# A change to a kernel

A Trainium2 kernel in Tile. Each change is traced through the code before it is run; then its result is given, and at the end why.

## The inputs

From the reference program:

~~~python
D_MODEL = 1024
BATCH = 1
SEQ = 128
DEPTH = 1
DEC_BATCH = 1
DEC_SEQ = 512
PAST_LEN = 256
GRID_W = 64
POS_BASE = 10000.0
EPS = 1e-6
HG_HEADS = 4
HG_DK = 128
HG_DV = 128
HG_WIDTH = HG_HEADS * HG_DV
HG_CHUNK = 16
SG_GROUPS = 4
SG_WIDTH = 512
SG_GROUP_DIM = SG_WIDTH // SG_GROUPS
SG_CHUNK = 128
POOL_WINDOWS = (2, 4, 8, 16)
POOL_WIDTH = 512
POOL_GROUP_DIM = POOL_WIDTH // len(POOL_WINDOWS)
N_BRANCH = 3
IN_COLS = 5 * HG_WIDTH + 2 * SG_WIDTH + POOL_WIDTH + N_BRANCH * D_MODEL
D_FF = 2816
CONV_WIDTH = 3
N_MOD = 6
kernel_name = "hybrid_hgrn2_sgmlp_pool_diffusion_step"
_drawn_inputs = setup_inputs
def setup_inputs(seed: int = 0) -> dict:
    key = jax.random.key(seed)
    ks = jax.random.split(key, 32)
    f32 = jnp.float32
    nrm = lambda k, shape, s: jax.random.normal(k, shape, f32) * s
    D = D_MODEL
    return {
        'x_prompt': nrm(ks[0], (BATCH, SEQ, D), 1.0),
        'x_sample': nrm(ks[1], (DEC_BATCH, DEC_SEQ, D), 1.0),
        'c': nrm(ks[2], (DEC_BATCH, D), 1.0),
        'state_hgrn': nrm(ks[3], (DEC_BATCH, DEPTH, 2, HG_HEADS, HG_DK, HG_DV), 0.5),
        'c_ctx': nrm(ks[4], (D,), 1.0),
        'norm_mix': 1.0 + nrm(ks[5], (DEPTH, D), 0.05),
        'norm_ffn': 1.0 + nrm(ks[6], (DEPTH, D), 0.05),
        'w_ada': nrm(ks[7], (DEPTH, D, N_MOD * D), 0.5 * D ** -0.5),
        'b_ada': nrm(ks[8], (DEPTH, N_MOD * D), 0.02),
        'w_in': nrm(ks[9], (DEPTH, D, IN_COLS), D ** -0.5),
        'lb_logits': nrm(ks[10], (DEPTH, 2, HG_WIDTH), 0.5),
        'hg_norm': 1.0 + nrm(ks[11], (DEPTH, HG_DV), 0.05),
        'w_branch_hg': nrm(ks[12], (DEPTH, HG_WIDTH, D), HG_WIDTH ** -0.5),
        'w_branch_sg': nrm(ks[13], (DEPTH, SG_WIDTH, D), SG_WIDTH ** -0.5),
        'w_branch_pool': nrm(ks[14], (DEPTH, POOL_WIDTH, D), POOL_WIDTH ** -0.5),
        'w_out': nrm(ks[15], (DEPTH, D, D), D ** -0.5),
        'sg_norm': 1.0 + nrm(ks[16], (DEPTH, SG_WIDTH), 0.05),
        'sg_w': nrm(ks[17], (DEPTH, SG_GROUPS, SG_CHUNK, SG_CHUNK), SG_CHUNK ** -0.5),
        'sg_b': 1.0 + nrm(ks[18], (DEPTH, SG_GROUPS, SG_CHUNK), 0.1),
        'pool_w': nrm(ks[19], (DEPTH, len(POOL_WINDOWS), POOL_GROUP_DIM, POOL_GROUP_DIM), POOL_GROUP_DIM ** -0.5),
        'pool_scale': 1.0 + nrm(ks[20], (DEPTH, POOL_WIDTH), 0.1),
        'ffn_up': nrm(ks[21], (DEPTH, D, 2 * D_FF), D ** -0.5),
        'ffn_conv_w': nrm(ks[22], (DEPTH, CONV_WIDTH, 2 * D_FF), CONV_WIDTH ** -0.5),
        'ffn_conv_b': nrm(ks[23], (DEPTH, 2 * D_FF), 0.02),
        'ffn_down': nrm(ks[24], (DEPTH, D_FF, D), D_FF ** -0.5),
        'final_norm': 1.0 + nrm(ks[25], (D,), 0.05),
    }
def setup_inputs(seed=0):
    import zlib
    import numpy as np
    out = dict(_drawn_inputs(seed))
    spreads = {}
    factors = {'state_hgrn': 25.202,
     'norm_ffn': 4.078,
     'hg_norm': 8.0,
     'sg_norm': 8.0,
     'sg_b': 5.271,
     'pool_scale': 4.014,
     'ffn_conv_b': 8.0}
    for name, (base, spread) in spreads.items():
        noise = np.random.default_rng([zlib.crc32(name.encode()), seed]).standard_normal(out[name].shape)
        drawn = base * np.exp(spread * noise) if base else spread * noise
        out[name] = __import__('jax').numpy.asarray(drawn.astype(out[name].dtype))
    for name, factor in factors.items():
        out[name] = (out[name] * factor).astype(out[name].dtype)
    return out
~~~

## The kernel

This version passes the check below. Parts that the changes do not touch are left out, as marked.

~~~python
from contextlib import ExitStack
import numpy as np
import concourse.bass as bass
import concourse.tile as tile
from concourse import mybir
from concourse._compat import with_exitstack
F32 = mybir.dt.float32
F32R = mybir.dt.float32r
I32 = mybir.dt.int32
AF = mybir.ActivationFunctionType
ALU = mybir.AluOpType
PSUM = bass.MemoryType.PSUM
P = 128
D = 1024
KD = D // P
TS, TP = 512, 128
T = TS + TP
NT = T // P
HALF = T // 2
GAP = 4
TF = T + GAP
H = TF // 2
DFF = 2816
NFF = DFF // P
HK = KD // 2
WBUFS = 9
NH = 4
# ... lines 28 to 31 left out
OFF_Q, OFF_FF, OFF_FB, OFF_ZI, OFF_ZG, OFF_ZU, OFF_ZV, OFF_ZP, OFF_GATE = (
# ... lines 33 to 36 left out
for _n, _w in (("c", 16), ("norm_mix", 8), ("norm_ffn", 8), ("hg_norm", 1), ("sg_norm", 4),
# ... lines 38 to 41 left out
def level_view(t, lo, n, m):
    a = t[:]
    return bass.AP(a.tensor, a.offset + lo, [list(a.ap[0]), [2 * m, n // (2 * m)], [m + T, 2], [1, m]])
def sibling_view(t, first, step, x, n, m):
    a = t[:]
    return bass.AP(a.tensor, a.offset + first, [list(a.ap[0]), [2, n // (2 * m)], [step, 2], [0, m]])
@with_exitstack
def block_kernel(ctx: ExitStack, tc, x_prompt, x_sample, state, w_ada, w_in, w_bhg, w_bsg,
                 w_bpool, w_out, ffn_up, ffn_down, final_norm, sg_b, params, sg_wT, pool_w,
# ... lines 51 to 53 left out
    ctx.enter_context(tc.manual_schedule(engines={mybir.EngineType.PE}))
    def pool(stack, name, bufs=1, space=None, side="left"):
        kw = {"side": side}
        if space is not None:
            kw = {"space": space}
        return stack.enter_context(tc.tile_pool(name=name, bufs=bufs, reuse_waits="tile", **kw))
    keep = pool(ctx, "keep")
    small = pool(ctx, "small", bufs=4)
    wpool = pool(ctx, "wpool")
    mpool = pool(ctx, "mpool")
    h1st = ExitStack()
    hpool = pool(h1st, "hpool")
    dram = ctx.enter_context(tc.tile_pool(name="dram", bufs=1, space=bass.MemoryType.DRAM))
# ... lines 67 to 76 stand in the diff
    rowsr = spool.tile([16, 2, 512], F32R, name="rowsr")
    rtabr, rselr = rowsr[:, 0, :], rowsr[:, 1, :].rearrange("p (i t) -> p i t", i=4)
    ctab = spool.tile([P, 512], F32, name="ctab")
    pk = keep.tile([P, NPK], F32, name="pk")
    ident = keep.tile([P, P], F32, name="ident")
    def par(name, i=0, n=1):
        a = PK[name][0] + i
        return pk[:, a:a + n]
    negh, lbe, lbr = (keep.tile([P, 8], F32, name=n) for n in ("negh", "lbe", "lbr"))
    nc.gpsimd.memset(negh[:], -0.5)
    nc.scalar.activation(lbe[:], negh[:], AF.Sigmoid)
    def rsqrt_mean(out, ss, n, eps=EPS):
        nc.gpsimd.tensor_scalar(out, ss, 1.0 / n, eps, op0=ALU.mult, op1=ALU.add)
        nc.gpsimd.tensor_tensor(out, out, negh[:, :ss.shape[-1]], op=ALU.pow)
    def split(hi, lo, src):
        nc.scalar.activation(hi, src, AF.Copy)
        nc.vector.tensor_tensor(lo, src, hi.bitcast(F32), op=ALU.subtract)
    def wraw(parts, nk, pl=None, bufs=4):
        raw = (pl or wpool).tile([P, 1024], F32, tag="raw", name="raw", bufs=bufs)
        n = sum(src.shape[-1] for _, src in parts)
        dst = raw[:, 0:nk * n].rearrange("p (a b) -> p a b", a=nk)
        for c0, src in parts:
            nc.sync.dma_start(dst[:, :, c0:c0 + src.shape[-1]], src)
        return dst
    def wpair(raw):
        nk, n = raw.shape[1:]
        return tuple(wpool.tile([P, 1024], F32R, tag="w", name=name, bufs=WBUFS)[:, 0:nk * n]
                     .rearrange("p (a b) -> p a b", a=nk) for name in ("wh", "wl"))
    def wsplit(raw):
# ... lines 106 to 111 stand in the diff
        return (w, ((n * 512, 512),), 2 * q, 2)
    def unit_parts(u):
        w, spans, k0, nk = u
        at, parts = 0, []
        for c0, n in spans:
# ... lines 117 to 129 stand in the diff
            + [rows_unit(w_out, n, q) for n in range(2) for q in range(4)]
            + [rows_unit(ffn_down, n, q) for n in range(2) for q in range(NFF // 2)])
    planned, fetched = iter(plan), []
    def fetch(n):
        while len(fetched) < n:
            u = next(planned, None)
            if u is None:
                return
            fetched.append((u, wsplit(wraw(unit_parts(u), u[3]))))
    def unit(u, ahead=2):
        fetch(1)
        got, ws = fetched.pop(0)
        assert got[1:] == u[1:] and got[0] is u[0]
        fetch(ahead)
        return ws
    def mm3(out, ws, xs, first, last, more=False):
        (wh, wl), (xh, xl) = ws, xs
        nc.tensor.matmul(out, lhsT=wh, rhs=xh, start=first, stop=False, skip_group_check=more)
        nc.tensor.matmul(out, lhsT=wh, rhs=xl, start=False, stop=False, skip_group_check=more)
        nc.tensor.matmul(out, lhsT=wl, rhs=xh, start=False, stop=last, skip_group_check=more)
    now, due = [0], []
    def later(n, fn):
        at = now[0] + n
        i = sum(d <= at for d, _ in due)
        due.insert(i, (at, fn))
    def tick():
        now[0] += 1
        while due and due[0][0] <= now[0]:
            due.pop(0)[1]()
    def drain():
        while due:
            due.pop(0)[1]()
    def features(ps, ws, xs, spans, nk=KD):
        for i, (a, b) in spans:
            for k in range(nk):
                mm3(ps[:, i, 0:b - a], ws(k) if callable(ws) else tuple(w[:, k, :] for w in ws),
                    tuple(x[:, k, a:b] for x in xs), k == 0, k == nk - 1)
                if k % 2 == 1:
                    tick()
    def tokens(w, n, xs, tile_, done, ahead=True):
        ws = [unit(rows_unit(w, n, q), 0) for q in range(4)]
        for i in range(NT):
            ps = tile_()
            for k in range(KD):
                mm3(ps, tuple(t[:, k, i * P:(i + 1) * P] for t in xs), tuple(w[:, k % 2, :] for w in ws[k // 2]),
                    k == 0, k == KD - 1)
                if k == KD - 1:
                    done(i, ps)
                if k % 2 == 1:
                    if i == NT - 1 and ahead:
                        fetch(min(k // 2 + 1, 3))
                    tick()
# ... lines 182 to 204 left out
    cs = keep.tile([P, KD, 32], F32, name="cs")
    nc.gpsimd.memset(cs[:], 0.0)
    def ada(raw, k0, ps, mixed=True):
        nk, n = raw.shape[1:]
        for k in range(nk):
            w = raw[:, k, :].rearrange("p (a g c) -> p g a c" if mixed else "p (g a c) -> p g a c", g=4, c=32)
            for g in range(4):
                tile_ = slice(32 * g, 32 * g + 32)
                nc.tensor.matmul(ps[tile_, 0:n // 4], lhsT=cs[:, k0 + k, :], rhs=w[:, g], start=(k0 + k == 0),
                                 stop=(k0 + k == KD - 1), tile_position=(0, 32 * g))
    sc1, sh1, sc2, sh2 = (keep.tile([P, KD, 2], F32, name=n) for n in ("sc1", "sh1", "sc2", "sh2"))
# ... lines 216 to 222 left out
    def set_shift(sh, base, j, t):
        n = t.shape[1]
        nc.vector.tensor_tensor(sh[:, j:j + n, :], t, wide(par("b_ada", base * KD + j, n)), op=ALU.add)
    def set_scale(sc, base, gain, j, t):
        n = t.shape[1]
        jj = base * KD + j
        nc.vector.tensor_tensor(sc[:, j:j + n, :], t, wide(b1[:, jj:jj + n]), op=ALU.add)
        nc.vector.tensor_tensor(sc[:, j:j + n, :], sc[:, j:j + n, :], wide(par(gain, j, n)), op=ALU.mult)
    gscr = dram.tile([2, 2, D], F32, name="gscr")
    def load_gate(pl, n):
        g = pl.tile([P, 2, D], F32, tag="gbc", name="gbc", bufs=1)
        a = gscr[:]
        nc.sync.dma_start(g[:], bass.AP(a.tensor, a.offset + n * 2 * D, [[0, P], [D, 2], [1, D]]))
        return g
# ... lines 237 to 254 stand in the diff
        nc.vector.tensor_tensor(xts[i][:, 512:], xts[i][:, 512:], ctab[:], op=ALU.add)
    def factor(i):
        ss = small.tile([P, 1], F32, name="ss")
        nc.scalar.activation(junk[:], xts[i][:], AF.Square, accum_out=ss[:])
        rs[i] = small.tile([P, 1], F32, name="rs")
        rsqrt_mean(rs[i][:], ss[:], D)
    def scaled(i):
        xns[i] = spool.tile([P, D], F32, tag="xn", name="xn", bufs=3)
        nc.vector.tensor_scalar(xns[i][:], xts[i][:], rs[i][:], None, op0=ALU.mult)
    def transpose1(i):
        pts[i] = [psA.tile([P, 4, P], F32, tag="zv", name="pt", bufs=6) for hf in range(2)]
        for k in range(KD):
            nc.tensor.transpose(pts[i][k // 4][:, k % 4, :], xns[i][:, k * P:(k + 1) * P], ident[:])
    def transposed1(i, halves=(0, 1)):
        for hf in halves:
            copy = (nc.scalar.copy, nc.vector.tensor_copy)[hf]
            copy(xnT[:, hf * 4:hf * 4 + 4, i * P:(i + 1) * P], pts[i][hf][:])
    def conditioning():
        csig = keep.tile([P, 16], F32, name="csig")
        nc.scalar.activation(csig[:], par("c", 0, 16), AF.Sigmoid)
        nc.vector.tensor_tensor(cs[:, :, 0:2], par("c", 0, 16).rearrange("p (k v) -> p k v", v=2),
                                csig[:].rearrange("p (k v) -> p k v", v=2), op=ALU.mult)
        nc.vector.tensor_scalar(b1[:], par("b_ada", 0, 48), 1.0, None, op0=ALU.add)
    def mod1():
        for k in range(KD):
            ps = psB.tile([P, 64], F32, tag="ada", name="ps_ada", bufs=2)
            for half in range(2):
                ada(araw.pop(0), 4 * half, ps)
# ... lines 283 to 288 left out
                yield
    mods = mod1()
    with tc.manual_schedule(engines={mybir.EngineType.Activation, mybir.EngineType.DVE, mybir.EngineType.Pool}):
        nc.scalar.activation(rowsr[:], rows_[:], AF.Copy)
        pps = [psA.tile([P, 512], F32, tag="zv", name="pp", bufs=6) for i in range(4)]
# ... lines 294 to 322 left out
        ws = wh, wl
# ... lines 324 to 331 left out
    zv_ps = {i: psA.tile([P, 512], F32, tag="zv", name=f"zv{i}", bufs=6) for i in range(5)}
    for k in range(KD):
        if k % 2 == 0 and k:
            ws = wsplit(wzv[k // 2])
        if k + 3 < KD:
            load_mod(k + 3)
        if k % 2 == 0 and k + 2 < KD:
            load_zv(k // 2 + 1)
        if k == KD - 2:
# ... lines 341 to 343 left out
        for i in range(NT):
            tok = slice(i * P, (i + 1) * P)
            if k:
                mm3(zv_ps[i][:], tuple(x[:, k, tok] for x in hx), tuple(w[:, k % 2, :] for w in ws), False, k == KD - 1)
            elif i == 0:
                for x, w in ((0, 0), (0, 1), (1, 0)):
                    for r in range(NT):
                        nc.tensor.matmul(zv_ps[r][:], lhsT=hx[x][:, k, r * P:(r + 1) * P], rhs=ws[w][:, k % 2, :],
                                         start=(x + w == 0), stop=False)
            if i == 1:
                next(mods, None)
                next(mods, None)
    lb = keep.tile([P, 8], F32, name="lb")
    lb1 = keep.tile([P, 8], F32, name="lb1")
    tc.keep_in_program_order(nc.vector.tensor_tensor(lbe[:], par("lb", 0, 8), par("lb", 0, 8), op=ALU.subtract))
    nc.gpsimd.memset(lbr[:], float(np.e))
    nc.gpsimd.tensor_tensor(lbe[:], lbr[:], lbe[:], op=ALU.pow)
    nc.vector.reciprocal(lbr[:], lbe[:])
    nc.vector.tensor_tensor(lbe[:], lbe[:], lbr[:], op=ALU.mult)
    nc.vector.tensor_tensor(lb[:], lbe[:], lbe[:], op=ALU.subtract)
    nc.vector.tensor_scalar(lb1[:], lb[:], -1.0, 1.0, op0=ALU.mult, op1=ALU.add)
    for i in range(NT):
        nc.scalar.activation(vsg[:, i, :], zv_ps[i][:], AF.Gelu_apprx_tanh)
        ss = small.tile([P, 1], F32, name="ss")
        nc.scalar.activation(junk[:, :512], vsg[:, i, :], AF.Square, accum_out=ss[:])
        rs = small.tile([P, 1], F32, name="rs")
# ... lines 370 to 443 stand in the diff
            s = s2
            m *= 2
# ... lines 446 to 484 stand in the diff
                fetch_ada(3)
                if k == KD - 1:
                    if m in (2, 5):
                        ada_gate(m // 3, ps)
                    elif m == 3:
                        set_shift(sh2, 3, 0, per_feature(ps, KD))
                    else:
                        set_scale(sc2, 4, "norm_ffn", 0, per_feature(ps, KD))
# ... lines 493 to 507 stand in the diff
    oh = (og.tile([P, NH, T], F32R, name="ohgh"), og.tile([P, NH, T], F32R, name="ohgl"))
    hzst = ExitStack()
    hz = pool(hzst, "hz", side="right")
    hst = ExitStack()
    hp = pool(hst, "hp", side="right")
# ... lines 513 to 520 stand in the diff
        q = hz.tile([P, T], F32, tag="q", name="q", bufs=1)
        tot = hz.tile([P, 2, T], F32, tag="tot", name="tot", bufs=2)
        xk = hz.tile([P, 2, T], F32, tag="xk", name="xk", bufs=2)
        gz = hz.tile([P, T], F32, tag="gz", name="gz", bufs=2)
        def sig():
            return hz.tile([P, T], F32, tag="sig", name="sig", bufs=2)
        def forget(ps, d):
            at = slice(d * NH + h, d * NH + h + 1)
            for to, sign, bias in ((tot[:, 1 - d, :], 1.0, lb[:, at]), (xk[:, d, :], -1.0, 0.0)):
                sg = sig()
                nc.scalar.activation(halves(sg[:]), ps[:, :, 0:HALF], AF.Sigmoid, scale=sign)
                nc.scalar.activation(to, sg[:], AF.Identity, scale=lb1[:, at], bias=bias)
        def silu(ps, dst, scale):
            sg = sig()
            nc.scalar.activation(halves(sg[:]), ps[:, :, 0:HALF], AF.Sigmoid)
            nc.vector.scalar_tensor_tensor(halves(dst[:]), ps[:, :, 0:HALF], scale, halves(sg[:]),
                                           op0=ALU.mult, op1=ALU.mult)
        silu(z_cols(OFF_Q + h * P), q, float(P) ** -0.5)
        forget(z_cols(OFF_FF + h * P), 0)
        forget(z_cols(OFF_FB + h * P), 1)
        silu(z_cols(OFF_ZG + h * P), gz, 1.0)
        return q, tot, xk, gz
    def head(h, q, tot, xk, gz):
# ... lines 544 to 549 left out
        nc.vector.tensor_tensor(xq[:], tot[:], q[:].rearrange("p (a t) -> p a t", a=1).to_broadcast([P, 2, T]),
                                op=ALU.mult)
        kd = hp.tile([P, T], F32, tag="kd", name="kd", bufs=2)
        nc.vector.tensor_tensor(kd[:], xk[:, 0, :], xk[:, 1, :], op=ALU.add)
        def scores(ck, rhs):
            px = aux_tile("scores")
            for i in range(NT):
                nc.tensor.matmul(px[:, i, :], lhsT=ck[:, i * P:(i + 1) * P], rhs=rhs(i), start=True, stop=True)
            return px
        at = hp.tile([P, NT, P], F32, tag="at", name="at")
        yield 3
        px = scores(kd, lambda i: q[:, i * P:(i + 1) * P])
# ... lines 562 to 564 left out
        for n, m in enumerate(LEVELS):
# ... lines 566 to 570 left out
            px = scores(ck, lambda i: level_view(xq, i * P, P, m))
# ... lines 572 to 577 left out
            ev, od = (bass.AP(a.tensor, a.offset + o, [list(a.ap[0]), [2, 2 * x]]) for o in (0, 1))
# ... lines 579 to 582 left out
        for d, chunks in enumerate(((0, 1, 2, 4), (1, 2, 3, 4))):
            px = aux_tile("kt")
# ... lines 585 to 619 left out
        nc.vector.tensor_tensor(o[:], po[:, 0:NT, :],
                                rs[:].rearrange("p (i a) -> p i a", a=1).to_broadcast([P, NT, P]), op=ALU.mult)
        yield 6
        pt = aux_tile("ot")
        for i in range(NT):
            nc.tensor.transpose(pt[:, i, :], o[:, i, :], ident[:])
        og_ = hp.tile([P, T], F32, tag="kd", name="og_", bufs=2)
        nc.vector.scalar_tensor_tensor(og_[:].rearrange("p (i t) -> p i t", i=NT), pt[:, 0:NT, :],
                                       par("hg_norm"), gz[:].rearrange("p (i t) -> p i t", i=NT),
                                       op0=ALU.mult, op1=ALU.mult)
        split(oh[0][:, h, :], oh[1][:, h, :], og_[:])
    ready = []
    LEVEL_TICKS = (3, 3, 3, 3, 2, 2, 2)
    def all_heads():
        for h in range(NH):
            while len(ready) <= h:
                yield 1
            yield from head(h, *ready[h])
    steps = all_heads()
    def step():
        n = next(steps, None)
        if n is not None:
            later(n, step)
    step()
    for h in range(NH):
        ready.append(head_inputs(h))
    gates = []
    for tag in ("tot", "xk"):
        g = hz.tile([P, 2, T], F32, tag=tag, name="hgate2", bufs=2)
        gates += [g[:, 0, :], g[:, 1, :]]
    gates += [hz.tile([P, T], F32, tag=tag, name="hgate", bufs=b)[:]
              for tag, b in (("gz", 2), ("sig", 2), ("sig", 2), ("q", 1))]
    mst = ExitStack()
    for n, (what, j) in enumerate(HG_ORDER):
        if n == 6:
            drain()
            hst.close()
# ... lines 657 to 665 stand in the diff
    h1st.close()
    bst = ExitStack()
    bp = pool(bst, "bp")
    hfp = pool(bst, "hfp")
    b12st = ExitStack()
    b12p = pool(b12st, "b12p")
    gst = ExitStack()
    gp = pool(gst, "gp", side="right")
    gate = load_gate(gp, 0)
    x2 = mpool.tile([P, NT, D], F32, tag="m", name="x2")
    nc.sync.dma_start(x2[:, 0:4, :], xscr[:].rearrange("(i p) d -> p i d", p=P))
    nc.sync.dma_start(x2[:, 4, :], x_prompt[0])
    x2scr = dram.tile([P, NT, D], F32, name="x2scr")
    def quarter(pl, name):
        return tuple(pl.tile([P, HK, H], F32R, tag="bf", name=name + part, bufs=6) for part in "hl")
    b11, b21, b22 = (quarter(bp, name) for name in ("b11", "b21", "b22"))
    b12 = tuple(b12p.tile([P, HK, H], F32R, name="b12" + part) for part in "hl")
    h2 = hfp.tile([P, KD, TF], F32, tag="hf", name="h2")
    nc.vector.memset(h2[:, :, TS:TS + GAP], 0.0)
    for t in b12 + b22:
        nc.vector.memset(t[:, :, TS - H:TS - H + GAP].bitcast(F32), 0.0)
    nconv = keep.tile([P, 3 * NFF], F32, name="nconv")
    nc.vector.tensor_scalar(nconv[:], par("conv_w", 3 * NFF, 3 * NFF), -1.0, None, op0=ALU.mult)
    def residual(i, n, ps, t):
        sl = slice(n * 512, (n + 1) * 512)
        nc.vector.tensor_tensor(t, ps, gate[:, i // 4, sl], op=ALU.mult)
        nc.vector.tensor_tensor(x2[:, i, sl], x2[:, i, sl], t, op=ALU.add)
    def at_token(i):
        return i * P + (GAP if i == 4 else 0)
    first_half = keep.tile([P, 2, NT], F32, name="first_half")
    def squares(i, n, sq, r):
# ... lines 697 to 699 left out
        if n == 0:
            nc.gpsimd.tensor_scalar(fh, ss[:], 1.0 / D, EPS, op0=ALU.mult, op1=ALU.add)
# ... lines 702 to 705 left out
    def project(i, n, ps):
        residual(i, n, ps, hz.tile([P, T], F32, tag="gz", name="rt", bufs=2)[:, 0:512])
# ... lines 708 to 724 left out
        if i == 2:
            raws[2, 0] = up_raw(2, 0)
# ... lines 727 to 730 left out
    def transposed(i):
        pt = [up_tile().rearrange("p (k t) -> p k t", k=HK) for hf in range(2)]
        for k in range(KD):
            nc.tensor.transpose(pt[k // HK][:, k % HK, :], xns[i][:, k * P:(k + 1) * P], ident[:])
# ... lines 735 to 737 left out
        for c, op in ((sc2, ALU.mult), (sh2, ALU.add)):
            nc.vector.tensor_tensor(x[:, 0:HK, :], pt[0] if op == ALU.mult else x[:, 0:HK, :],
                                    c[:, 0:HK, vv:vv + 1].to_broadcast([P, HK, P]), op=op)
        for k in range(HK, KD):
            nc.scalar.activation(x[:, k, :], pt[1][:, k - HK, :], AF.Identity, bias=sh2[:, k, vv:vv + 1],
                                 scale=sc2[:, k, vv:vv + 1])
            if k == 5:
                yield
        parts = []
        if t0 < H:
            c = slice(t0, min(t1, H))
            parts += [(b, c, h2[:, k:k + HK, c]) for k, b in ((0, b11), (HK, b21))]
        if t1 > H:
            c = slice(max(t0, H), t1)
            parts += [(b, slice(c.start - H, c.stop - H), h2[:, k:k + HK, c]) for k, b in ((0, b12), (HK, b22))]
        for (hi, lo), c, src in parts:
            nc.scalar.activation(hi[:, :, c], src, AF.Copy)
        yield
        for (hi, lo), c, src in parts:
            nc.vector.tensor_tensor(lo[:, :, c], src, hi[:, :, c].bitcast(F32), op=ALU.subtract)
        yield
    pst = ExitStack()
    ps_f = pool(pst, "ps_f", bufs=8, space=PSUM)
    def up_tile():
        return ps_f.tile([P, 512], F32, tag="up", name="up")[:]
# ... lines 763 to 770 stand in the diff
        nc.vector.tensor_tensor(s, a21, a22, op=ALU.add)
        nc.vector.tensor_tensor(a21, a21, half_of(raws[p, 0], 0), op=ALU.add)
        forms[p, "sum"] = s
    def sums2(p):
        a11, a12 = (half_of(raws[p, 0], n) for n in range(2))
        nc.vector.tensor_tensor(a11, a11, forms[p, "sum"], op=ALU.add)
        nc.vector.tensor_tensor(a12, a12, a11, op=ALU.add)
    def high(p, what, src, room=None):
        room = room or wpair(src)
        if len(src.shape) == 3 and src.shape[1] == HK:
            hi, lo = room[0][:, 0:HK, :], room[0][:, HK:KD, :]
        else:
            hi, lo = room
        nc.scalar.activation(hi, src, AF.Copy)
        forms[p, what] = (hi, lo, src)
    def low(p, what):
        hi, lo, src = forms[p, what]
        nc.vector.tensor_tensor(lo, src, hi.bitcast(F32), op=ALU.subtract)
    def one_form():
        return (wpool.tile([P, 1024], F32R, tag="w", name="ws", bufs=WBUFS)[:].rearrange("p (k c) -> p k c", k=KD),)
    def of(p, what, n=None):
        hi, lo = forms[p, what][0:2]
        return (hi, lo) if n is None else (half_of(hi, n), half_of(lo, n))
    def first_unit(p):
        raws[p, 0] = up_raw(p, 0)
        if p == 0:
            room = tuple(hz.tile([P, 2, T], F32, tag="xk", name="w2", bufs=2)[:].rearrange("p a b -> p (a b)")
                         [:, 0:D].bitcast(F32R).rearrange("p (k c) -> p k c", k=KD) for _ in range(2))
            high(p, "A1", raws[p, 0], room)
            low(p, "A1")
        else:
            hi = one_form()[0]
            nc.scalar.activation(hi, raws[p, 0], AF.Copy)
            los = [hz.tile([P, T], F32, tag="sig", name="w2", bufs=2)[:, 0:512].bitcast(F32R)
                   .rearrange("p (k c) -> p k c", k=HK) for _ in range(2)]
            for n in range(2):
                nc.vector.tensor_tensor(los[n], half_of(raws[p, 0], n), half_of(hi, n).bitcast(F32), op=ALU.subtract)
            forms[p, "A1"] = (hi, los)
    def product(p, what, bank, xs, first=False):
        if what[0:2] == "A1":
            hi, lo = forms[p, "A1"][0:2]
            n = int(what[2])
            ws = (half_of(hi, n), lo[n] if isinstance(lo, list) else half_of(lo, n))
        elif what == "s":
            ws = of(p, "s")
        else:
            ws = of(p, *{"t": ("tu", 0), "u": ("tu", 1), "w": ("wA", 0), "A22": ("wA", 1)}[what])
        for k in range(HK):
            mm3(bank[:, 0:H], tuple(w[:, k, :] for w in ws), tuple(x[:, k, :] for x in xs),
                first and k == 0, k == HK - 1, not first)
# ... lines 821 to 848 left out
    def input_sums(n, a, b):
        x11, x12, x21, x22 = (f[:, :, a:b] for f in (f11, f12, f21, f22))
# ... lines 851 to 866 left out
    q1, q2, t3, q4 = (tuple(tp.tile([P, HK, H], F32R, name=name + part) for part in "hl")
                      for name in ("q1", "q2", "t3", "q4"))
    EARLY = 3
    SEEN = TS + GAP - H
    def plain(s, half, xs):
        bank = up_tile()
# ... lines 873 to 926 left out
    parts = {}
    def down(i, n, k, ws, piece=None):
        t0 = at_token(i)
        for c, ps in pss[i] if piece is None else [pss[i][piece]]:
            mm3(ps, tuple(t[:, t0:t0 + P] for t in parts[n, k]), tuple(w[:, k % 2, c] for w in ws),
                k == 0, k == NFF - 1)
    for p in range(1, NFF + 1):
# ... lines 934 to 970 left out
        if not real:
            pss = [[(slice(0, 512), up_tile())] for i in range(NT)]
            ws = unit(rows_unit(ffn_down, 0, 0), 0)
# ... lines 974 to 1014 left out
    gate = load_gate(lp, 1)
# ... lines 1016 to 1028 left out
        nc.scalar.activation(h0, h0, AF.Copy, scale=rs[:])
# ... lines 1030 to 1034 left out
    for at, (n, k) in enumerate(order):
# ... lines 1036 to 1042 left out
        if k % 2 == 0:
            ws = unit(rows_unit(ffn_down, n, k // 2))
# ... lines 1045 to 1103 left out
def layout(i):
# ... lines 1105 to 1108 left out
    parts = {"c": feat(np.concatenate([i["c"], i["c_ctx"][None]])),
# ... lines 1110 to 1141 left out
~~~

## The check

Each version is built for the chip and then run in the instruction-level simulator with its race detector on. The run must end, and the outputs must be finite and agree with the reference within bounds. A version can fail by a data race, a semaphore race, a deadlock, NaN or inf, wrong values, a read of memory that it has not written, or a refusal by the build. The simulator fills memory that was never written with NaN and refuses most reads of bytes that still belong to an earlier tile. Tile gives a tile its slot at its first write; tiles of one tag take their slots in the order in which the code first writes them, while other ready work may be reordered; a deadlock over slots is found when the kernel is built.

## Change 1, to the kernel above

~~~diff
--- before.py
+++ after.py
@@ -67,10 +67,14 @@
     st = ExitStack()
     zst = ExitStack()
     vp = pool(zst, "vp", side="right")
-    vsg = vp.tile([P, NT, 512], F32, name="vsg")
+    ZA, ZB, ZW = 8, 8 + TS + 16, 8 + TS + 16 + TP + 8
+    def wide_scratch(name):
+        return vp.tile([P, 4 * ZW], F32, tag="vs", name=name, bufs=1)
+    vsg = wide_scratch("vsg")[:, 0:NT * 512].rearrange("p (i c) -> p i c", i=NT)
     spool = pool(st, "spool", side="right")
-    psA = pool(st, "psA", space=PSUM)
-    psB = pool(st, "psB", space=PSUM)
+    psst = ExitStack()
+    psA = pool(psst, "psA", space=PSUM)
+    psB = pool(psst, "psB", space=PSUM)
     xnT = mpool.tile([P, KD, T], F32, tag="m", name="xnT")
     xts = [spool.tile([P, D], F32, name=f"xt{i}") for i in range(NT)]
     rows_ = spool.tile([16, 2, 512], F32, name="rows_")
@@ -106,6 +110,8 @@
         ws = wpair(raw)
         split(*ws, raw)
         return ws
+    def half_of(t, n):
+        return t[:, n * HK:(n + 1) * HK, :]
     def cols_unit(w, c0, nk=KD):
         return (w, ((c0, P),), 0, nk)
     def rows_unit(w, n, q):
@@ -117,13 +123,9 @@
             parts.append((at, w[k0 * P:(k0 + nk) * P, c0:c0 + n].rearrange("(k p) c -> p k c", p=P)))
             at += n
         return parts
-    def branch_units(gcol, w_b):
-        return [u for j in range(KD) for u in (cols_unit(w_in, gcol + j * P), cols_unit(w_b, j * P, NH))]
     HG_ORDER = ([("g", j) for j in range(6)]
                 + [("b", 0), ("b", 1), ("b", 2), ("g", 6), ("b", 3), ("b", 4), ("b", 5), ("g", 7), ("b", 6), ("b", 7)])
-    plan = ([cols_unit(w_in, c + g * P) for c in (OFF_ZU, OFF_ZP) for g in range(NH)]
-            + branch_units(OFF_GATE + D, w_bsg) + branch_units(OFF_GATE + 2 * D, w_bpool)
-            + [rows_unit(w_in, OFF_ZI // 512, q) for q in range(4)]
+    plan = ([rows_unit(w_in, OFF_ZI // 512, q) for q in range(4)]
             + [cols_unit(w_in, c + h * P) for h in range(NH) for c in (OFF_Q, OFF_FF, OFF_FB, OFF_ZG)]
             + [cols_unit(w_in, OFF_GATE + j * P) if what == "g" else cols_unit(w_bhg, j * P, NH)
                for what, j in HG_ORDER]
@@ -237,18 +239,19 @@
     xscr = dram.tile([TS, D], F32, name="xscr")
     ZS = ((0, (0, HALF)), (1, (HALF, T)))
     hx = (hpool.tile([P, KD, T], F32R, name="h1h"), hpool.tile([P, KD, T], F32R, name="h1l"))
+    vscr = dram.tile([P, NT, 512], F32, name="vscr")
     junk = spool.tile([P, D], F32, name="junk")
     def modulate1(k, between=lambda: None):
-        full = spool.tile([P, T], F32, tag="full", name="full", bufs=2)
+        full = xnT[:, k, :]
         if k == 0:
             nc.vector.tensor_scalar(full[:, 0:TS], xnT[:, k, 0:TS], sc1[:, k, 0:1], sh1[:, k, 0:1],
                                     op0=ALU.mult, op1=ALU.add)
         for v, a, b in ((0, 0, TS), (1, TS, T))[k == 0:]:
             nc.scalar.activation(full[:, a:b], xnT[:, k, a:b], AF.Identity,
                                  bias=sh1[:, k, v:v + 1], scale=sc1[:, k, v:v + 1])
-        nc.scalar.activation(hx[0][:, k, :], full[:], AF.Copy)
+        nc.scalar.activation(hx[0][:, k, :], full, AF.Copy)
         between()
-        nc.vector.tensor_tensor(hx[1][:, k, :], full[:], hx[0][:, k, :].bitcast(F32), op=ALU.subtract)
+        nc.vector.tensor_tensor(hx[1][:, k, :], full, hx[0][:, k, :].bitcast(F32), op=ALU.subtract)
     rs, xns, pts = {}, {}, {}
     def positions(i):
         nc.vector.tensor_tensor(xts[i][:, 0:512], xts[i][:, 0:512], pps[i][:], op=ALU.add)
@@ -370,74 +373,163 @@
         rsqrt_mean(rs[:], ss[:], 512)
         nc.vector.tensor_scalar(vsg[:, i, :], vsg[:, i, :], rs[:], None, op0=ALU.mult)
     st.close()
-    pst = ExitStack()
-    ps_aux = pool(pst, "ps_aux", bufs=2, space=PSUM)
-    ps_mm = pool(pst, "ps_mm", bufs=2, space=PSUM)
-    def mm_tile(name="mm"):
-        return ps_mm.tile([P, 2, 512], F32, tag="mm", name=name)
-    def aux_tile(name="aux"):
-        return ps_aux.tile([P, 8, P], F32, tag="aux", name=name)
-    merged = mpool.tile([P, KD, T], F32, tag="m", name="merged")
+    zk = pool(zst, "zk", side="right")
+    def store_v(i, ps):
+        vt = zk.tile([P, T], F32, tag="u", name="v", bufs=4)[:, 0:512]
+        nc.scalar.activation(vt, ps, AF.Copy)
+        nc.sync.dma_start(vscr[:, i, :], vt)
+    tokens(w_in, OFF_ZI // 512, hx, lambda: psA.tile([P, 512], F32, tag="zv", name="zi", bufs=6)[:], store_v, False)
+    psst.close()
+    zps = ExitStack()
+    ps_px = pool(zps, "ps_px", bufs=1, space=PSUM)
+    ps_q = pool(zps, "ps_q", bufs=5, space=PSUM)
+    def px_tile(name="px"):
+        return ps_px.tile([P, 2, 512], F32, tag="px", name=name)
+    def q_tile():
+        return ps_q.tile([P, 512], F32, tag="q", name="q")[:, 0:HALF]
     def halves(ap):
         return ap.rearrange("p (h c) -> p h c", h=2)
-    zk = pool(zst, "zk", side="right")
-    sgw = zk.tile([P, NH, P], F32, name="sgw")
+    x11, x12, x21, x22 = (xnT[:, a:a + HK, c:c + HALF] for a in (0, HK) for c in (0, HALF))
+    zq1, zq2, zt3, zq4 = (tuple(zk.tile([P, HK, HALF], F32R, name=name + part) for part in "hl")
+                          for name in ("zq1", "zq2", "zt3", "zq4"))
+    nc.vector.tensor_tensor(x11, x11, x12, op=ALU.subtract)
+    split(zq1[0][:], zq1[1][:], x11)
+    nc.vector.tensor_tensor(x12, x22, x12, op=ALU.subtract)
+    nc.vector.scalar_tensor_tensor(x22, x11, -1.0, x22, op0=ALU.mult, op1=ALU.subtract)
+    split(zq2[0][:], zq2[1][:], x22)
+    split(zt3[0][:], zt3[1][:], x12)
+    nc.vector.scalar_tensor_tensor(x21, x21, -1.0, x22, op0=ALU.mult, op1=ALU.subtract)
+    split(zq4[0][:], zq4[1][:], x21)
+    z11, z21, z22 = (tuple(x[:, a:a + HK, c:c + HALF] for x in hx) for a, c in ((0, 0), (HK, 0), (HK, HALF)))
+    merged = mpool.tile([P, KD, T], F32, tag="m", name="merged")
+    sgw = zk.tile([P, NH, P], F32, tag="sgw", name="sgw", bufs=1)
     nc.sync.dma_start(sgw[:], sg_wT)
     sgb = zk.tile([P, NH, P], F32, name="sgb")
     nc.sync.dma_start(sgb[:], sg_b)
-    pw = zk.tile([P, NH, P], F32, name="pw")
-    nc.sync.dma_start(pw[:], pool_w)
     edge = zk.tile([P, 4, 2, 8], F32, name="edge")
     nc.sync.dma_start(edge[:], edge_c)
     gb = zk.tile([P, 2, 256], F32, name="gb")
     nc.sync.dma_start(gb[:], gate_b)
     def branch_operand(pl, name):
-        return (pl.tile([P, NH, T], F32R, tag="oh", name=name + "h"),
-                pl.tile([P, NH, T], F32R, tag="ol", name=name + "l"))
-    osg = (zk.tile([P, NH, T], F32R, name="osgh"), zk.tile([P, NH, T], F32R, name="osgl"))
-    opl = (zk.tile([P, NH, T], F32R, name="oplh"), zk.tile([P, NH, T], F32R, name="opll"))
-    def z_cols(c0):
-        ws = unit(cols_unit(w_in, c0))
-        ps = mm_tile()
-        features(ps, ws, hx, ZS)
-        return ps
+        return (pl.tile([P, NH, T], F32R, tag="oh", name=name + "h", bufs=1),
+                pl.tile([P, NH, T], F32R, tag="ol", name=name + "l", bufs=1))
+    osg = branch_operand(zk, "osg")
+    zpairs = iter([OFF_ZU, OFF_ZU + 2 * P] + [OFF_GATE + D + j * P for j in range(0, KD, 2)]
+                  + [OFF_ZP, OFF_ZP + 2 * P] + [OFF_GATE + 2 * D + j * P for j in range(0, KD, 2)])
+    def pair_forms():
+        c0 = next(zpairs, None)
+        if c0 is None:
+            yield None
+        raws = [wraw(unit_parts(cols_unit(w_in, c)), KD) for c in (c0, c0 + P)]
+        a11, a12, a21, a22 = (half_of(r, n) for r in raws for n in range(2))
+        sm = zk.tile([P, HK * P], F32, tag="s", name="s", bufs=1)[:].rearrange("p (k c) -> p k c", k=HK)
+        nc.vector.tensor_tensor(sm, a21, a22, op=ALU.add)
+        nc.vector.tensor_tensor(a21, a21, a11, op=ALU.add)
+        f = {}
+        def put(ws, *names):
+            for n, name in enumerate(names):
+                f[name] = tuple(half_of(w, n) for w in ws)
+        put(wsplit(raws[0]), "A11", "A12")
+        nc.vector.tensor_tensor(a11, a11, sm, op=ALU.add)
+        nc.vector.tensor_tensor(a12, a12, a11, op=ALU.add)
+        ws = wpool.tile([P, 1024], F32R, tag="w", name="ws", bufs=WBUFS)[:].rearrange("p (k c) -> p k c", k=KD)
+        f["s"] = half_of(ws, 0), half_of(ws, 1)
+        split(*f["s"], sm)
+        put(wsplit(raws[0]), "t", "u")
+        yield f
+        put(wsplit(raws[1]), "w", "A22")
+        yield f
+    pending = []
+    def z_pair(done, extra=()):
+        f = made.pop()
+        extra = list(extra) + [lambda: None] * 2
+        def product(bank, what, xs, first=False):
+            for k in range(HK):
+                mm3(bank, tuple(w[:, k, :] for w in f[what]), tuple(x[:, k, :] for x in xs),
+                    first and k == 0, k == HK - 1, not first)
+                if k % 2 == 1:
+                    tick()
+        a, b = q_tile(), q_tile()
+        product(a, "A11", z11, True)
+        product(b, "A12", z21, True)
+        while pending:
+            pending.pop(0)()
+        g0, g1 = (zk.tile([P, T], F32, tag="u", name="z", bufs=4) for _ in range(2))
+        ev = zk.tile([P, 3 * HALF], F32, tag="ev", name="ev", bufs=2)[:].rearrange("p (n t) -> p n t", n=3)
+        nc.scalar.activation(ev[:, 0, :], a, AF.Copy)
+        c = q_tile()
+        product(c, "s", zq1, True)
+        forms = pair_forms()
+        nc.scalar.activation(ev[:, 1, :], c, AF.Copy)
+        nc.vector.tensor_tensor(g0[:, 0:HALF], b, ev[:, 0, :], op=ALU.add)
+        product(a, "t", zq2)
+        nc.scalar.activation(ev[:, 2, :], a, AF.Copy)
+        following = next(forms)
+        extra[0]()
+        product(c, "u", z22)
+        if following:
+            next(forms)
+            made.append(following)
+        nc.vector.tensor_tensor(g0[:, HALF:], c, ev[:, 2, :], op=ALU.add)
+        done(0, g0)
+        product(a, "w", zt3)
+        nc.vector.tensor_tensor(g1[:, HALF:], a, ev[:, 1, :], op=ALU.add)
+        extra[1]()
+        def rest():
+            product(a, "A22", zq4)
+            done(1, g1, a)
+        pending.append(rest)
+    def activated(func):
+        def done(n, g, a=None):
+            if n == 0:
+                nc.scalar.activation(g[:], g[:], func)
+            else:
+                nc.scalar.activation(g[:, HALF:], g[:, HALF:], func, scale=-1.0)
+                nc.scalar.activation(g[:, 0:HALF], a, func, scale=-1.0)
+        return done
     def spatial(g, u):
-        px = aux_tile()
+        px = px_tile()[:].rearrange("p a (b c) -> p (a b) c", c=P)
         for i in range(NT):
             nc.tensor.matmul(px[:, i, :], lhsT=vsg[:, i, g * P:(g + 1) * P], rhs=sgw[:, g, :], start=True, stop=True)
-        mix = zk.tile([P, NT, P], F32, tag="mix", name="mix", bufs=2)
+        mix = zk.tile([P, 3 * HALF], F32, tag="ev", name="mix", bufs=2)[:, 0:T].rearrange("p (a b) -> p a b", a=NT)
         bias = sgb[:, g:g + 1, :].to_broadcast([P, NT, P])
-        nc.vector.scalar_tensor_tensor(mix[:], px[:, 0:NT, :], par("sg_norm", g), bias, op0=ALU.mult, op1=ALU.add)
-        mixf = mix[:].rearrange("p a b -> p (a b)")
+        nc.vector.scalar_tensor_tensor(mix, px[:, 0:NT, :], par("sg_norm", g), bias, op0=ALU.mult, op1=ALU.add)
+        mixf = mix.rearrange("p a b -> p (a b)")
         nc.vector.tensor_tensor(mixf, mixf, u[:], op=ALU.mult)
         split(osg[0][:, g, :], osg[1][:, g, :], mixf)
-    for g in range(NH):
-        ps = z_cols(OFF_ZU + g * P)
-        u = zk.tile([P, T], F32, tag="u", name="u", bufs=4)
-        nc.scalar.activation(halves(u[:]), ps[:, :, 0:HALF], AF.Gelu_apprx_tanh)
-        later(14, lambda g=g, u=u: spatial(g, u))
+    forms = pair_forms()
+    made = [next(forms)]
+    next(forms)
+    gelu = activated(AF.Gelu_apprx_tanh)
+    for g0 in (0, 2):
+        def gelu_done(n, u, a=None, g0=g0):
+            gelu(n, u, a)
+            later(6, lambda: spatial(g0 + n, u))
+        z_pair(gelu_done)
     def pool_out(g, pooled):
-        px = ps_aux.tile([P, 2, 512], F32, tag="aux", name="px")
+        px = px_tile()
         for h, (a, b) in ZS:
             nc.tensor.matmul(px[:, h, 0:HALF], lhsT=pw[:, g, :], rhs=pooled[:, a:b], start=True, stop=True)
         nc.scalar.activation(halves(opl[0][:, g, :]), px[:, :, 0:HALF], AF.Copy, scale=par("pool_scale", g))
         nc.vector.scalar_tensor_tensor(halves(opl[1][:, g, :]), px[:, :, 0:HALF], par("pool_scale", g),
                                        halves(opl[0][:, g, :].bitcast(F32)), op0=ALU.mult, op1=ALU.subtract)
-    ZA, ZB, ZW = 8, 8 + TS + 16, 8 + TS + 16 + TP + 8
-    for g in range(NH):
-        ps = z_cols(OFF_ZP + g * P)
+    scratch_ = []
+    def pooling(g, z):
         w = WINDOWS[g]
-        zp = zk.tile([P, ZW], F32, tag="zp", name="zp", bufs=2)
+        if not scratch_:
+            a = wide_scratch("pooling")
+            scratch_.extend(a[:, n * ZW:(n + 1) * ZW] for n in range(4))
+        zp, *ws = scratch_[g % 2], scratch_[2], scratch_[3]
         for a, b in ((0, ZA), (ZA + TS, ZB), (ZB + TP, ZW)):
             nc.vector.memset(zp[:, a:b], 0.0)
-        nc.scalar.activation(zp[:, ZA:ZA + HALF], ps[:, 0, 0:HALF], AF.Copy)
-        nc.scalar.activation(zp[:, ZA + HALF:ZA + TS], ps[:, 1, 0:TS - HALF], AF.Copy)
-        nc.scalar.activation(zp[:, ZB:ZB + TP], ps[:, 1, TS - HALF:HALF], AF.Copy)
+        for sign, src, a, b in z:
+            nc.scalar.activation(zp[:, a + ZA:b + ZA] if b <= TS else zp[:, a + ZB - TS:b + ZB - TS], src, AF.Copy,
+                                 scale=sign)
         s = zp
         lo, hi = 0, ZW
         m = 1
         while m < w:
-            s2 = zk.tile([P, ZW], F32, tag="ws", name="ws", bufs=2)
+            s2 = ws[m.bit_length() % 2]
             a, b = (1, 0) if m == 1 else (m // 2, m // 2)
             lo, hi = lo + a, hi - b
             nc.vector.tensor_tensor(s2[:, lo:hi], s[:, lo - a:hi - a], s[:, lo + b:hi + b], op=ALU.add)
@@ -446,39 +538,28 @@
         e = w // 2
         for r, c0 in ((0, ZA), (1, ZA + TS - e)):
             step = ZB - ZA if r == 0 else ZB + TP - ZA - TS
-            a = s[:]
+            a = s
             view = bass.AP(a.tensor, a.offset + c0, [list(a.ap[0]), [step, 2], [1, e]])
             nc.vector.tensor_tensor(view, view, edge[:, g:g + 1, r, 0:e].to_broadcast([P, 2, e]), op=ALU.mult)
         pooled = zk.tile([P, T], F32, tag="u", name="pooled", bufs=4)
         for z0, a, b in ((ZA, 0, TS), (ZB, TS, T)):
             nc.vector.scalar_tensor_tensor(pooled[:, a:b], s[:, z0:z0 + b - a], 1.0 / w, zp[:, z0:z0 + b - a],
                                            op0=ALU.mult, op1=ALU.subtract)
-        later(8, lambda g=g, pooled=pooled: pool_out(g, pooled))
-    def gate_cols(j, gcol, g):
-        ps = z_cols(gcol + j * P)
-        nc.scalar.activation(halves(g), ps[:, :, 0:HALF], AF.Sigmoid)
-    def branch_cols(j, w_b, o, g, first=False):
-        ps = mm_tile()
-        features(ps, unit(cols_unit(w_b, j * P, NH)), o, ZS, NH)
-        if first:
-            nc.vector.tensor_tensor(halves(merged[:, j, :]), ps[:, :, 0:HALF], halves(g), op=ALU.mult)
-        else:
-            nc.vector.tensor_tensor(halves(g), ps[:, :, 0:HALF], halves(g), op=ALU.mult)
-            nc.vector.tensor_tensor(merged[:, j, :], merged[:, j, :], g, op=ALU.add)
+        later(8, lambda: pool_out(g, pooled))
     ada_plan = [(m, k) for m in (2, 5, 3, 4) for k in range(KD)]
     ada_raws = []
     def fetch_ada(n):
         while ada_plan and len(ada_raws) < n:
             m, k = ada_plan.pop(0)
-            ada_raws.append(wraw(unit_parts((w_ada, ((m * D, D),), k, 1)), 1, zk, 3))
+            ada_raws.append(wraw(unit_parts((w_ada, ((m * D, D),), k, 1)), 1))
     def ada_gate(n, ps):
-        g = zk.tile([P, 256], F32, tag="g", name="g", bufs=1)
-        nc.vector.tensor_tensor(g[:], ps, gb[:, n, :], op=ALU.add)
+        g = zk.tile([P, HK * P], F32, tag="s", name="g", bufs=1)[:, 0:256]
+        nc.vector.tensor_tensor(g, ps, gb[:, n, :], op=ALU.add)
         for q in range(4):
             nc.sync.dma_start(gscr[n, :, q * 256:(q + 1) * 256], g[32 * q:32 * q + 2, :])
     def ada_rest():
         for m in (2, 5, 3, 4):
-            ps = aux_tile()[:, 0:2, :].rearrange("p a b -> p (a b)")
+            ps = ps_px.tile([P, 256], F32, tag="ada", name="ada")[:]
             for k in range(KD):
                 fetch_ada(1)
                 ada(ada_raws.pop(0), k, ps, m in (3, 4))
@@ -493,15 +574,51 @@
                 if k % 2 == 1:
                     yield
     rest = ada_rest()
-    def branch(gcol, w_b, o, first):
-        for j in range(KD):
-            g = zk.tile([P, T], F32, tag="u", name="gate", bufs=4)
-            gate_cols(j, gcol, g[:])
+    def products(j, w_b, o, gates, first):
+        raw = wraw(unit_parts((w_b, ((j * P, 2 * P),), 0, NH)), NH)
+        both = tuple(zk.tile([P, NH, 2 * P], F32R, tag="wb", name="wb", bufs=2)[:] for _ in range(2))
+        split(*both, raw)
+        def columns(n):
             next(rest)
-            branch_cols(j, w_b, o, g[:], first)
-    branch(OFF_GATE + D, w_bsg, osg, True)
-    branch(OFF_GATE + 2 * D, w_bpool, opl, False)
+            ps = px_tile()
+            features(ps, tuple(x[:, :, n * P:(n + 1) * P] for x in both), o, ZS, NH)
+            g, m = gates[n], merged[:, j + n, :]
+            nc.vector.tensor_tensor(halves(m if first else g[:]), ps[:, :, 0:HALF], halves(g[:]), op=ALU.mult)
+            if not first:
+                nc.vector.tensor_tensor(m, m, g[:], op=ALU.add)
+        return [lambda n=n: columns(n) for n in range(2)]
+    sigmoid = activated(AF.Sigmoid)
+    def gate_pair(extra):
+        gates = []
+        def done(n, g, a=None):
+            gates.append(g)
+            sigmoid(n, g, a)
+        z_pair(done, extra)
+        return gates
+    extra = ()
+    for j in range(0, KD, 2):
+        gates = gate_pair(extra)
+        extra = products(j, w_bsg, osg, gates, True)
+    for g0 in (0, 2):
+        def pool_done(n, g, a=None, g0=g0):
+            parts = [(-1.0, a, 0, HALF)] if n else [(1.0, g[:, 0:HALF], 0, HALF)]
+            parts += [((1.0, -1.0)[n], g[:, x:y], x, y) for x, y in ((HALF, TS), (TS, T))]
+            pooling(g0 + n, parts)
+        z_pair(pool_done, extra)
+        if extra:
+            extra = ()
+            opl = branch_operand(zk, "opl")
+            pw = zk.tile([P, NH, P], F32, tag="sgw", name="pw", bufs=1)
+            nc.sync.dma_start(pw[:], pool_w)
+    for j in range(0, KD, 2):
+        gates = gate_pair(extra)
+        extra = products(j, w_bpool, opl, gates, False)
+    while pending:
+        pending.pop(0)()
+    for f in extra:
+        f()
     drain()
+    zps.close()
     zst.close()
     ogst = ExitStack()
     og = pool(ogst, "og")
@@ -513,8 +630,19 @@
     masks = hp.tile([P, len(LEVELS), P], I32, name="masks")
     nc.sync.dma_start(masks[:], masks_c)
     v = hp.tile([P, NT, 512], F32, name="v")
-    tokens(w_in, OFF_ZI // 512, hx, lambda: mm_tile()[:, 0, :],
-           lambda i, ps: nc.scalar.activation(v[:, i, :], ps, AF.Copy))
+    nc.sync.dma_start(v[:], vscr[:])
+    pst = ExitStack()
+    ps_aux = pool(pst, "ps_aux", bufs=2, space=PSUM)
+    ps_mm = pool(pst, "ps_mm", bufs=2, space=PSUM)
+    def mm_tile(name="mm"):
+        return ps_mm.tile([P, 2, 512], F32, tag="mm", name=name)
+    def aux_tile(name="aux"):
+        return ps_aux.tile([P, 8, P], F32, tag="aux", name=name)
+    def z_cols(c0):
+        ws = unit(cols_unit(w_in, c0))
+        ps = mm_tile()
+        features(ps, ws, hx, ZS)
+        return ps
     def flat(t):
         return t[:].rearrange("p a b -> p (a b)")
     def head_inputs(h):
@@ -657,9 +785,13 @@
             mg = pool(mst, "mg", side="right")
             mx = (mg.tile([P, KD, T], F32R, name="mh"), mg.tile([P, KD, T], F32R, name="ml"))
         if what == "g":
-            gate_cols(j, OFF_GATE, gates[j])
+            ps = z_cols(OFF_GATE + j * P)
+            nc.scalar.activation(halves(gates[j]), ps[:, :, 0:HALF], AF.Sigmoid)
         else:
-            branch_cols(j, w_bhg, oh, gates[j])
+            ps, g = mm_tile(), gates[j]
+            features(ps, unit(cols_unit(w_bhg, j * P, NH)), oh, ZS, NH)
+            nc.vector.tensor_tensor(halves(g), ps[:, :, 0:HALF], halves(g), op=ALU.mult)
+            nc.vector.tensor_tensor(merged[:, j, :], merged[:, j, :], g, op=ALU.add)
             split(mx[0][:, j, :], mx[1][:, j, :], merged[:, j, :])
     pst.close()
     ogst.close()
@@ -763,8 +895,6 @@
     raws, forms, banks, us, evs, accs = {}, {}, {}, {}, {}, {}
     def up_raw(p, s):
         return wraw(unit_parts(cols_unit(ffn_up, (p + s * NFF) * P)), KD)
-    def half_of(t, n):
-        return t[:, n * HK:(n + 1) * HK, :]
     def sums(p):
         s = hz.tile([P, T], F32, tag="q", name="s", bufs=1)[:, 0:512].rearrange("p (k c) -> p k c", k=HK)
         a21, a22 = (half_of(raws[p, 1], n) for n in range(2))
~~~

### Trace

1. Hunks, in order:
 - vsg moves to tag "vs" (bufs 1, 4*672 floats). psA/psB move to stack psst.
 - half_of moves up. The plan loses the ZU/ZP/branch units and starts with the ZI rows.
 - vscr is added (DRAM). modulate1 writes in place into xnT instead of "full".
 - The z phase: tokens for ZI go through vscr; PSUM pools become px, ada and q; zq1..zq4, pair_forms and z_pair are new; spatial and pooling are rewritten.
 - fetch_ada moves from a zk pool of 3 raws to wpool's tag "raw". Its PSUM tile becomes "ada". The gate tile uses tag "s".
 - products, gate_pair and the driving loops are new.
 - v is loaded from vscr; ps_aux/ps_mm open later; the g/b columns are inlined.

2. Is the seven-product scheme right? With S = A21+A22: sm = S, a21 becomes w = A21+A11, a11 becomes t = A11+S, a12 becomes u = A12+t. On the tokens: q1 = x11-x12, t3 = x22-x12, q2 = x12-x11-x22, q4 = x11+x22-x12-x21.
 - g0 left is A11x11 + A12x21.
 - g0 right, S q1 + u x22 + A11x11 + t q2, reduces to A11x12 + A12x22.
 - a + w t3 + S q1 is -(A21x12 + A22x22), and a + w t3 + A22 q4 is -(A21x11 + A22x21). `scale=-1.0` and pool_done's signs undo both. The algebra holds.

3. Accumulation across reads: bank a gets first_mm at "A11", is copied out, then takes "t", "w", "A22" with start=False. The Trainium skill's PSUM page says a read or an ACT/DVE write leaves the written bits alone and that a synchronised read in mid-group is allowed. Each q tile is 2 KiB, one bank, so no other group's first_mm clears it. Banks: px 2 + ada 1 + q 5 = 8. For q, the previous a,b,c plus the new a,b make 5, and b is free before the new c.

4. xnT shares tag "m" (bufs 1) with merged. Its last readers are the zq splits, traced before merged's first write in columns(0). hx keeps the unmodified operand for z11, z21, z22, so the in-place x edits do no harm.

5. Could pool_out run before `opl` exists? In the first pool pair done(0) queues it for 8 ticks. After that come "w" (2 ticks) and columns(1) (two spans of NH=4, 4 ticks): 6. The 8th falls in the next pair's "A11", after opl and pw are made. Closed by the count.

6. Pool scratch: zp alternates between slots 0 and 1. `ws[m.bit_length() % 2]` gives 1,0,1,0 for m=1,2,4,8, so s2 never equals s. 4*672 = 2688 ≥ 2560, the vsg size. vsg's last reader, spatial(3), is traced earlier.

7. Tag "w", 9 slots: a pair takes 2 (A) + 1 (s) + 2 (t,u) + 2 (w,A22). At `following = next(forms)` products A11, A12, s and t are issued, so 4 stay live and 5 new ones make 9. The last two come after "u" releases two. It fits exactly.

8. Tag "u", 4 slots: at the first pool pair's g1 write, gate 1, pooled and g1 are live, with g0 read by pooling and gate 0 released by columns(0). Enough.

9. next(rest) is called 4 products x 2 columns x 2 branches = 16 times against 32/2 = 16 yields. zpairs holds 12 against 2+4+2+4 calls. No StopIteration.

10. Space in the z phase: zk = zq 40960 + sgw 2048 + sgb 2048 + edge 256 + gb 2048 + oh/ol 20480 + s 2048 + u 10240 + ev 7680 + wb 8192 = 96000 B. With vs 10752, raw+w 53248, mpool 20480 and hx 40960 this is 221440 B plus keep and small, whose sizes are partly left out. The same count for the kernel before is 213760 plus the same, already above 208 KiB, so the builder's limit there is not that figure. Against 229376 B (224 KiB) some 7900 B remain for keep and small. NPK is not printed, so no refusal can be derived.

11. Tag "raw" in wpool, bufs=4. Who holds slots? pair_forms takes two. raws[0] is not released until the t/u split, which needs `a11 + sm`, and sm needs raws[1]. products takes one, briefly. fetch_ada now also draws here: `ada_raws.append(wraw(unit_parts(...), 1))` has no pl, so wpool. After each matmul group `fetch_ada(3)` refills to three, so at every yield three ada tiles are loaded and unconsumed.

12. Early trip, gate j=2: following takes raws[0], raws[1] with none of ada live. columns(0) then consumes ada0 and ada1 and leaves ada2,3,4; with raws[1] that is 4. It fits.

13. Middle trip, gate j=4: ada4,5,6 are live and raws[0] takes the fourth slot, so raws[1] must wait. Does that stall? PE's next work after "t" is `extra[0]()`, whose next(rest) runs the ada4 and ada5 matmuls on data already loaded. That frees a slot and raws[1] loads. No cycle here.

14. First pool pair: extra still holds the j=6 columns. columns(0) consumes ada12,13 and columns(1) consumes ada14,15, ending with ada16,17,18 live (ada_plan still has 13 entries). Then `extra = ()`.

15. Second pool pair: `following = next(forms)` builds the forms for gate pair j=0 of the pool branch. raws[0] takes the fourth raw slot. raws[1] needs a fifth, or the release of ada16, 17 or 18. This time extra is `[lambda: None] * 2`, so no next(rest) runs. The following gate_pair(()) for j=0 has none either. The next next(rest) sits in columns(0) of products j=0, run within gate pair j=2.

16. PE keeps code order (`tc.manual_schedule(engines={mybir.EngineType.PE})`). Before the ada16 matmuls it must issue gate pair j=0's `product(c, "s", zq1, True)`. That needs sm = a21 + a22, both halves of raws[1]. raws[1] needs a slot that only the ada16..18 matmuls give up, or raws[0], which itself waits on sm. Could the ada tiles be placed later instead? They were first written earlier in the tag's order, so they hold the slots. The cycle closes on every schedule. The version before held its ada raws in a separate zk set of 3, so this wait is new.

17. Remaining places: v's load from vscr follows the stores through tracked DRAM tile dependences. mm_tile and aux_tile are defined before head_inputs uses them.

18. Weighing: the arithmetic, PSUM, w, u and ev slots close. Space is unproven either way because of unseen lines. The raw-slot cycle (ada16,17,18 + raws[0], with raws[1] waiting) is certain and should be met while the kernel is built, as a deadlock over slots.

Verdict before the run: it deadlocks (chance of passing: 4 in 100).

### Result

The version deadlocked.

~~~text
DeadlockException: Deadlock detected!
Tile x2_5811 (needed by I-5812, InstDMACopy from kernel.py::808) is waiting for a slot of tag 'm' of pool 'mpool' (bufs=1); all of that tag's slots are held by merged_1021.
Tile raw_2401 (needed by I-2402, InstDMACopy from kernel.py::103) is waiting for a slot of tag 'raw' (without tag= or offset=, a tile's tag is its name) of pool 'wpool' (bufs=4); all of that tag's slots are held by raw_2192, raw_2267, raw_2273, raw_2399.
If the tiles on a line above must be live at the same time, raise bufs= for their tag or give some of them another tag.
  line 1268, in kernel: with tile.TileContext(nc) as tc:
~~~

## Trying a fix

Steps 15 and 16 found it: raw_2192, raw_2267 and raw_2273 match the three ada tiles, raw_2399 is `raws[0]`, and raw_2401 is `raws[1]`, waiting in `wraw` under bufs=4. The waiting x2_5811 is downstream. The ada prefetch must leave two slots for each pair.

~~~diff
--- before.py
+++ after.py
@@ -564,5 +564,5 @@
                 fetch_ada(1)
                 ada(ada_raws.pop(0), k, ps, m in (3, 4))
-                fetch_ada(3)
+                fetch_ada(2)
                 if k == KD - 1:
                     if m in (2, 5):
~~~

At each yield two ada tiles stay live, so `raws[0]` and `raws[1]` bring tag "raw" to exactly 4. Each `next(rest)` consumes two tiles requested earlier, and the raw of `products` waits only on splits whose slots earlier PE work frees. No space is added. The "w" and "u" tags remain tight, and the deadlock may have hidden a later slot, space or value fault, but the counts close. Chance of passing: 82 in 100.

The patched version passed the check.

The run confirms that two ada tiles beside one pair fit the four raw slots, and that no other fault stops the check; the patched version was not run on a chip. The patch cures the fault and gives up one tile of ada prefetch. "At each yield two ada tiles stay live" is false at the sixteenth, where none is left. "Each `next(rest)` consumes two tiles requested earlier" is false of the first, which requests both itself. "The ada prefetch must leave two slots for each pair" is too strict: step 13 shows that one free slot is enough where `extra[0]()` calls `next(rest)` before the forms are needed. Two are needed at the second pool pair, where no such call comes first.

## Why change 1 failed

The rule that decides the case is that a tile keeps its slot until its readers have finished, and that PE, under manual_schedule, does not move a later matmul ahead of an earlier one. The first part shows in the message's slot list and the second in the code. Before the change the ada weights had three slots of their own in zk, so a prefetch that nobody consumed for two pairs could not hold up a pair's weights.

On a chip. The build stops while the instructions are being ordered, so no program exists and nothing reaches a chip.

The trace in hindsight. The verdict before the run was right. One sentence of step 11 is too broad: three ada tiles are not held at every yield, because `ada_plan` has 32 entries, so two are held at the fifteenth yield and none at the sixteenth. The deadlock comes after the eighth, where three are held, so the verdict does not depend on it.

Steps 14 to 16 decided it. Step 13 also holds: at gate j=4 `extra[0]()` frees a slot before the forms are needed.

Step 10 rested on the left-out size of `NPK` and closed nothing. The result shows no space refusal, only a stop over slots, and the patched version, which adds no space, passed. It keeps the product scheme of steps 2 and 3 unchanged, so its pass bears that arithmetic out.

To carry over. When a change moves a prefetched stream into a tag that other loads use, count the prefetched tiles still held at a point where their consumer is not called, and check that PE's next products do not need a slot those tiles hold.
